# A change to a kernel

A Trainium2 kernel in raw Bass for eight cores. Each change is traced through the code before it is run; then its result is given, and at the end why.

## The inputs

From the reference program:

~~~python
D_MODEL = 1024
BATCH = 8
SEQ = 4096
DEPTH = 1
D_RNN = 1024
RNN_BLOCKS = 16
RNN_BLOCK_W = D_RNN // RNN_BLOCKS
CONV_W = 4
LRU_C = 8.0
N_Q_HEADS = 16
N_KV_HEADS = 4
GROUP = N_Q_HEADS // N_KV_HEADS
HEAD_DIM = 64
D_ATTN = N_Q_HEADS * HEAD_DIM
D_KV = N_KV_HEADS * HEAD_DIM
WINDOW = 128
BLOCK = 128
ALIBI_MAX_BIAS = 8.0
N_BRANCH = 2
EPS = 1e-6
SPLIT_SIZES = (D_RNN, D_RNN, D_ATTN, D_KV, D_KV, D_ATTN, N_BRANCH * D_MODEL)
D_IN = sum(SPLIT_SIZES)
SPLIT_POINTS = tuple(int(v) for v in np.cumsum(SPLIT_SIZES)[:-1])
def setup_inputs(seed: int = 0) -> dict:
    key = jax.random.key(seed)
    ks = jax.random.split(key, 16)
    f32 = jnp.float32
    x = jax.random.normal(ks[0], (BATCH, SEQ, D_MODEL), f32)
    pre_norm_g = 1.0 + 0.05 * jax.random.normal(ks[1], (DEPTH, D_MODEL), f32)
    w_in = jax.random.normal(ks[2], (DEPTH, D_MODEL, D_IN), f32) * D_MODEL ** -0.5
    b_gate = 0.01 * jax.random.normal(ks[3], (DEPTH, N_BRANCH * D_MODEL), f32)
    conv_w = jax.random.normal(ks[4], (DEPTH, CONV_W, D_RNN), f32) * CONV_W ** -0.5
    conv_b = 0.01 * jax.random.normal(ks[5], (DEPTH, D_RNN), f32)
    w_rg_a = jax.random.normal(ks[6], (DEPTH, RNN_BLOCKS, RNN_BLOCK_W, RNN_BLOCK_W), f32) * RNN_BLOCK_W ** -0.5
    b_rg_a = 0.01 * jax.random.normal(ks[7], (DEPTH, RNN_BLOCKS, RNN_BLOCK_W), f32)
    w_rg_x = jax.random.normal(ks[8], (DEPTH, RNN_BLOCKS, RNN_BLOCK_W, RNN_BLOCK_W), f32) * RNN_BLOCK_W ** -0.5
    b_rg_x = 0.01 * jax.random.normal(ks[9], (DEPTH, RNN_BLOCKS, RNN_BLOCK_W), f32)
    a0 = jax.random.uniform(ks[10], (DEPTH, D_RNN), f32, minval=0.9, maxval=0.999)
    a_base = a0 ** (1.0 / LRU_C)
    lru_lambda = jnp.log(a_base) - jnp.log1p(-a_base)
    attn_sinks = 0.5 * jax.random.normal(ks[11], (DEPTH, N_Q_HEADS), f32)
    w_rnn_out = jax.random.normal(ks[12], (DEPTH, D_RNN, D_MODEL), f32) * D_RNN ** -0.5
    w_attn_out = jax.random.normal(ks[13], (DEPTH, D_ATTN, D_MODEL), f32) * D_ATTN ** -0.5
    w_out = jax.random.normal(ks[14], (DEPTH, D_MODEL, D_MODEL), f32) * D_MODEL ** -0.5
    post_norm_g = 1.0 + 0.05 * jax.random.normal(ks[15], (DEPTH, D_MODEL), f32)
    return {"x": x, "pre_norm_g": pre_norm_g, "w_in": w_in, "b_gate": b_gate,
            "conv_w": conv_w, "conv_b": conv_b, "w_rg_a": w_rg_a, "b_rg_a": b_rg_a,
            "w_rg_x": w_rg_x, "b_rg_x": b_rg_x, "lru_lambda": lru_lambda,
            "attn_sinks": attn_sinks, "w_rnn_out": w_rnn_out, "w_attn_out": w_attn_out,
            "w_out": w_out, "post_norm_g": post_norm_g}
~~~

## The kernel

This version passes the check below. Parts that the changes do not touch are left out, as marked.

~~~python
import numpy as np
from contextlib import ExitStack
import concourse.bass as bass
import concourse.mybir as mybir
from concourse.bass_utils import run_bass_kernel_spmd
F32 = mybir.dt.float32
BF16 = mybir.dt.bfloat16
AF = mybir.ActivationFunctionType
ALU = mybir.AluOpType
D = 1024
T = 4096
TC = 512
# ... lines 13 to 19 stand in the diff
PV_CB = 32
PV_BA = 40
PV_BX = 48
PV_LAM = 56
PV_BG = 64
PV_QS = 80
PV_SINK = 88
# ... lines 27 to 42 stand in the diff
            return i
def head(p, h, i):
    return 8 * p + 4 * (i // 2) + 2 * h + i % 2
def steps(nch):
    for tt in range(4):
        yield "Fs", 0, tt
# ... lines 49 to 130 stand in the diff
    if ph == "ML":
        return [("ml", ch, 2 * i), ("ml", ch, 2 * i + 1)]
    if ph == "MO":
        return [("mo", ch, 2 * i), ("mo", ch, 2 * i + 1)]
    if ph in ("RX", "RG", "K", "Q", "V", "AG", "T", "PV", "YT", "O", "Ft"):
        return [(ph, ch, i)]
    return []
def pieces_of(ph, i):
    if ph == "RX":
        return [P_RX + i // 2]
    if ph == "RG":
        return [P_RG + i // 2]
    if ph == "K":
        return [P_K]
    if ph == "V":
        return [P_V]
    if ph == "Q":
        return [P_Q + i // 2]
    if ph == "AG":
        return [P_AG + i // 4 * 2, P_AG + i // 4 * 2 + 1]
    if ph == "ML":
# ... lines 152 to 157 stand in the diff
    def inp(name, shape):
# ... lines 159 to 165 stand in the diff
    dmask_d = inp("dmask", [128, 2, 256])
# ... lines 167 to 173 stand in the diff
    gpost = sb("gpost", [128, 1024], F32)
    dmask = sb("dmask_sb", [128, 2, 256], F32)
    pv = sb("pv", [128, PV_N], F32)
# ... lines 177 to 181 left out
    hb = [sb("hb%d" % i, [128, 1024], BF16) for i in range(2)]
    xres = [sb("xres%d" % i, [128, 1024], F32) for i in range(2)]
    ot = [sb("ot%d" % i, [128, 1024], F32) for i in range(2)]
# ... lines 185 to 201 stand in the diff
    cvb = [sb("cvb%d" % i, [128, TC], BF16) for i in range(2)]
    cstate = sb("cstate", [128, 8, 4], F32)
    hstate = sb("hstate", [128, 8], F32)
# ... lines 205 to 207 left out
    nhalf = sb("nhalf", [128, 1], F32)
    nm = [sb("nm%d" % i, [128, 4], F32) for i in range(2)]
    den = [sb("den%d" % i, [128, 8], F32) for i in range(2)]
# ... lines 211 to 227 stand in the diff
        for key in ring_tiles(ph, ch, i):
            t = len(ring)
            ring[key] = (t, t % 6, t // 6)
    uses, use_of, last_tile = [], {}, []
    for ph, ch, i in order:
# ... lines 233 to 238 left out
    def bank(key):
        return BK[ring[key][1]]
    with ExitStack() as es:
        S = {name: es.enter_context(nc.semaphore("s_" + name)) for name in SEMS}
        block = es.enter_context(nc.Block())
        def freed(key):
            return S["bank%d" % ring[key][1]]
# ... lines 246 to 249 left out
        def wait_tile(e, key):
            e.wait_ge(S["tiles"], ring[key][0] + 1)
        def wait_read(e, key):
            t, b, k = ring[key]
            e.wait_ge(S["bank%d" % b], k + 1)
        @block.sync
        def _(e):
            e.dma_start(out=pv[:], in_=pvec).then_inc(S["ld_pv"], 16)
            issued = 0
            def load_x(ch, tt):
                N = ch * 4 + tt
# ... lines 261 to 263 left out
            def load_res(ch, tt):
                N = ch * 4 + tt
# ... lines 266 to 268 left out
            for ph, ch, i in order:
                for p in pieces_of(ph, i):
                    while issued < min(use_of[ch, p] + NRING, len(uses)):
                        e.wait_ge(S["cast%d" % cast_of(uses[issued])], 16)
# ... lines 273 to 275 left out
                        e.dma_start(out=wring[s][:], in_=scr[uses[issued]]).then_inc(S["ws%d" % s], 16)
                        issued += 1
                if ph == "Fs" and ch == 0:
                    load_x(0, i)
                    if i == 0:
                        e.dma_start(out=gpre[:], in_=gbc[0]).then_inc(S["ld_gpre"], 16)
# ... lines 282 to 293 stand in the diff
                    N = ch * 4 + i // 2
                    e.wait_ge(S["ob"], N + 1)
                    e.dma_start(out=out[N * 128:(N + 1) * 128, :], in_=xres[N % 2][:]).then_inc(S["st%d" % (N % 2)], 16)
                    if i // 2 < 2:
                        load_res(ch, i // 2 + 2)
            for s in range(2):
                e.wait_ge(S["st%d" % s], 16 * nch * 2)
        @block.tensor
        def _(e):
            def weights(ph, ch, i, j=0):
                k = use_of[ch, pieces_of(ph, i)[j]]
                e.wait_ge(S["ws%d" % (k % NRING)], 16 * (k // NRING + 1))
                return wring[k % NRING]
            def project(key, ws, j, rhs):
                wait_room(e, key)
                for d in range(8):
                    ins = e.matmul(bank(key)[:], lhsT=ws[:, d, j * 128:(j + 1) * 128], rhs=rhs[:, d, :], start=(d == 0), stop=(d == 7))
                ins.then_inc(S["tiles"], 1)
            def AG(ch, i):
                t0 = i % 4 * 128
                wait_room(e, ("AG", ch, i))
                for k in range(2):
                    ws = weights("AG", ch, i, k)
                    for d in range(8):
                        ins = e.matmul(bank(("AG", ch, i))[:, k * 256:(k + 1) * 256], lhsT=hT[ch % 2][:, d, t0:t0 + 128],
# ... lines 319 to 331 stand in the diff
            def V(ch, i):
                ws = weights("V", ch, i)
                wait_room(e, ("V", ch, i))
                for k in range(2):
                    t0 = (2 * i + k) * 128
                    for d in range(8):
                        ins = e.matmul(bank(("V", ch, i))[:, k * 256:(k + 1) * 256], lhsT=hT[ch % 2][:, d, t0:t0 + 128],
                                       rhs=ws[:, d, :], start=(d == 0), stop=(d == 7))
                ins.then_inc(S["tiles"], 1)
            def GA(ch, c):
                n = ch * 8 + c
                if n == 0:
                    e.wait_ge(S["ld_wga"], 16)
                    e.wait_ge(S["ld_wgx"], 16)
                e.wait_ge(S["cvb"], n + 1)
                wait_room(e, ("ga", ch, c))
                e.matmul(bank(("ga", ch, c))[:], lhsT=wga[:, c, :], rhs=cvb[n % 2][:], start=True, stop=True).then_inc(S["tiles"], 1)
                wait_room(e, ("gx", ch, c))
                e.matmul(bank(("gx", ch, c))[:], lhsT=wgx[:, c, :], rhs=cvb[n % 2][:], start=True, stop=True).then_inc(S["tiles"], 1)
            def Sc(ch, k):
                u, h = k // 2, k % 2
                p, b = u // 4, u % 4
                H = ch * 16 + k
# ... lines 355 to 357 left out
                for r in range(2):
# ... lines 359 to 361 left out
                    for jj in range(2):
                        ins = e.matmul(SB[r][:, jj * 256:(jj + 1) * 256], lhsT=qT[pr, 4 * p + 2 * h + jj, b * 128:(b + 1) * 128],
                                       rhs=kbuf[p][pr, b * 128:b * 128 + 256], start=True, stop=True)
                    ins.then_inc(S["s_full"], 1)
            def Tr(ch, k):
                H = ch * 16 + k
# ... lines 368 to 370 left out
                for i in range(4):
                    for kb in range(2):
                        c0 = ((i // 2 * 2 + kb) * 2 + i % 2) * 128
                        ins = e.transpose(bb[:, c0:c0 + 128], P(H)[:, i, kb * 128:(kb + 1) * 128], ident[:])
                ins.then_inc(S["tiles"], 1)
            def PV(ch, u):
# ... lines 377 to 383 left out
                for r in range(2):
                    c0 = (2 * p + r) * 64
                    for j in range(4):
                        o0 = (4 * r + j) * 64
                        for kb in range(2):
                            ins = e.matmul(bank(("PV", ch, u))[:, o0:o0 + 64], lhsT=PT(u)[:, r * 2 + kb, j * 128:(j + 1) * 128],
                                           rhs=vbuf[:, b + kb, c0:c0 + 64], start=(kb == 0), stop=(kb == 1))
                ins.then_inc(S["tiles"], 1)
            def YT(ch, u):
                U = ch * 8 + u
                e.wait_ge(S["yg"], U + 1)
                wait_room(e, ("YT", ch, u))
                bb = bank(("YT", ch, u))[:].bitcast(BF16)
                for c in range(4):
                    ins = e.transpose(bb[:, c * 128:(c + 1) * 128], yg[U % 2][:, c * 128:(c + 1) * 128], ident[:])
                ins.then_inc(S["tiles"], 1)
            def ML(ch, m):
                ws = weights("ML", ch, m)
                project(("ml", ch, 2 * m), ws, 0, hT[ch % 2])
                project(("ml", ch, 2 * m + 1), ws, 1, hT[ch % 2])
            def MO(ch, m):
                ws = weights("MO", ch, m)
                if m == 0:
                    e.wait_ge(S["ygr"], ch * 8 + 8)
                project(("mo", ch, 2 * m), ws, 0, ygr[ch % 2])
# ... lines 409 to 425 stand in the diff
                e.wait_ge(S["h"], N + 1)
                if N == 0:
                    e.wait_ge(S["ident"], 1)
                wait_room(e, ("Ft", ch, tt))
                bb = bank(("Ft", ch, tt))[:].bitcast(BF16)
                for d in range(8):
                    ins = e.transpose(bb[:, d * 128:(d + 1) * 128], hb[N % 2][:, d * 128:(d + 1) * 128], ident[:])
                ins.then_inc(S["tiles"], 1)
            e.wait_ge(S["setup_v"], 1)
            for ph, ch, i in order:
                if ph == "RX":
                    RX(ch, i)
# ... lines 438 to 466 left out
        def _(e):
# ... lines 468 to 471 left out
            for ph, ch, i in order:
                if ph == "Fs":
                    N = ch * 4 + i
                    e.wait_ge(S["xt%d" % (N % 2)], 16 * (N // 2 + 1))
                    if N >= 2:
                        wait_tile(e, ("Ft", (N - 2) // 4, (N - 2) % 4))
# ... lines 478 to 480 left out
                elif ph == "Ft":
                    wait_tile(e, ("Ft", ch, i))
                    if ch >= 2 and i == 0:
                        wait_tile(e, ("ml", ch - 2, 15))
                    e.activation(out=hT[ch % 2][:, :, i * 128:(i + 1) * 128],
                                 in_=bank(("Ft", ch, i))[:].bitcast(BF16).rearrange("p (d t) -> p d t", d=8),
                                 func=AF.Identity).then_inc(freed(("Ft", ch, i)), 1)
                elif ph == "RX":
                    n = ch * 8 + i
                    wait_tile(e, ("RX", ch, i))
# ... lines 491 to 493 left out
                    e.activation(out=xr[n % 2][:, 3:3 + TC], in_=bank(("RX", ch, i))[:], func=AF.Identity).then_inc(freed(("RX", ch, i)), 1)
                elif ph == "CB":
# ... lines 496 to 498 left out
                        wait_tile(e, ("gx", (n - 2) // 8, (n - 2) % 8))
                    e.activation(out=cvb[n % 2][:], in_=cacc[n % 2][:], func=AF.Identity).then_inc(S["cvb"], 1)
                elif ph == "GA":
# ... lines 502 to 512 stand in the diff
                    wait_tile(e, ("gx", ch, i))
                    e.activation(out=W(n), in_=bank(("gx", ch, i))[:], func=AF.Tanh, scale=0.5,
                                 bias=dc[:, DC_HBX + i:DC_HBX + i + 1]).then_inc(freed(("gx", ch, i)), 1)
                    wait_read(e, ("ga", ch, i))
                    e.activation(out=A(n), in_=A(n), func=AF.Exp, scale=dc[:, DC_HS + i:DC_HS + i + 1],
                                 bias=dc[:, DC_HS + i:DC_HS + i + 1]).then_inc(S["a"], 1)
# ... lines 519 to 526 stand in the diff
                    if n >= 2:
                        e.wait_ge(S["ygr"], n - 1)
                    e.activation(out=TG[n % 2][:], in_=bank(("RG", ch, i))[:], func=AF.Tanh, scale=0.5).then_inc(S["tg"], 1)
                elif ph == "K":
# ... lines 531 to 533 left out
                    e.activation(out=kbuf[i][:, 128:128 + TC], in_=bank(("K", ch, i))[:], func=AF.Identity).then_inc(freed(("K", ch, i)), 1)
                elif ph == "Q":
                    wait_tile(e, ("Q", ch, i))
                    if ch:
                        e.wait_ge(S["s_full"], 32 * ch - (16 if i < 4 else 0))
                    e.activation(out=qT[:, i, :], in_=bank(("Q", ch, i))[:], func=AF.Identity,
                                 scale=pv[:, PV_QS + i:PV_QS + i + 1]).then_inc(freed(("Q", ch, i)), 1)
                elif ph == "V":
                    wait_tile(e, ("V", ch, i))
                    if ch:
                        e.wait_ge(S["vprev"], ch)
                    e.activation(out=vbuf[:, 1 + 2 * i:3 + 2 * i, :], in_=bank(("V", ch, i))[:].rearrange("p (t d) -> p t d", t=2),
# ... lines 546 to 554 stand in the diff
                    if H == 0:
                        e.wait_ge(S["setup_v"], 2)
                    u, h = i // 2, i % 2
# ... lines 558 to 597 stand in the diff
                                     bias=dc[:, DC_HBG + k * 8 + i:DC_HBG + k * 8 + i + 1]).then_inc(freed(("ml", ch, 2 * i + k)), 1)
                elif ph == "O":
                    N, hf = ch * 4 + i // 2, i % 2
                    k = 2 * N + hf
                    wait_tile(e, ("O", ch, i))
                    if k:
                        e.wait_ge(S["osq"], k)
                    if N >= 2:
                        e.wait_ge(S["ssr"], N - 1)
                    e.activation(out=junk[:], in_=bank(("O", ch, i))[:], func=AF.Square,
                                 accum_out=sso[:, N % 2 * 2 + hf:N % 2 * 2 + hf + 1]).then_inc(S["osq"], 1)
        @block.vector
        def _(e):
# ... lines 611 to 626 left out
            for ph, ch, i in order:
                if ph == "Fs":
                    N = ch * 4 + i
# ... lines 630 to 634 left out
                elif ph == "CV":
# ... lines 636 to 639 left out
                    for k in (2, 1, 0):
                        ins = e.scalar_tensor_tensor(out=cacc[n % 2][:], in0=xr[n % 2][:, k:k + TC],
# ... lines 642 to 657 left out
                elif ph == "RG":
                    n = ch * 8 + i
                    e.wait_ge(S["tg"], n + 1)
                    e.scalar_tensor_tensor(out=TG[n % 2][:], in0=TG[n % 2][:], scalar=1.0, in1=bank(("RG", ch, i))[:], op0=ALU.add,
                                           op1=ALU.mult).then_inc(freed(("RG", ch, i)), 1)
                elif ph == "RY":
                    n = ch * 8 + i
                    e.wait_ge(S["u"], n + 1)
                    if ch:
                        e.wait_ge(S["hst"], n - 7)
                    e.tensor_tensor_scan(out=W(n), data0=A(n), data1=W(n), initial=hstate[:, i:i + 1],
                                         op0=ALU.mult, op1=ALU.add).then_inc(S["y"], 1)
                    e.wait_ge(S["y"], n + 1)
                    e.tensor_copy(out=hstate[:, i:i + 1], in_=W(n)[:, TC - 1:TC]).then_inc(S["hst"], 1)
                    wait_read(e, ("RG", ch, i))
                    if ch >= 2:
                        wait_tile(e, ("mo", ch - 2, 14))
                    e.scalar_tensor_tensor(out=ygr[ch % 2][:, i, :], in0=TG[n % 2][:], scalar=0.5, in1=W(n), op0=ALU.mult,
                                           op1=ALU.mult).then_inc(S["ygr"], 1)
# ... lines 677 to 683 stand in the diff
                    u, h, s = i // 2, i % 2, H % 2
                    p = u // 4
                    if H == 0:
                        e.wait_ge(S["ld_dmask"], 16)
                    if H >= 2:
                        e.wait_ge(S["ex"], 4 * (H - 1))
                    if u % 4 == 0:
                        c0 = DC_NSINK + 8 * p + 4 * h
                        if H == 0:
                            e.wait_ge(S["setup_v"], 2)
                        e.tensor_copy(out=SC[s][:, :, 256:257], in_=dc[:, c0:c0 + 4].rearrange("p (a b) -> p a b", b=1)).then_inc(S["snk"], 1)
                    msk = dmask[:, 1, :] if ch == 0 and u % 4 == 0 else dmask[:, 0, :]
                    for k in range(4):
                        hd = 8 * p + 4 * h + k
                        e.wait_ge(S["s_full"], 2 * H + k // 2 + 1)
# ... lines 699 to 704 stand in the diff
                    if U >= 2:
                        wait_read(e, ("PV", (U - 2) // 8, (U - 2) % 8))
# ... lines 707 to 722 stand in the diff
                    for k in range(2):
                        wait_tile(e, ("mo", ch, 2 * i + k))
                        wait_read(e, ("ml", ch, 2 * i + k))
                        e.scalar_tensor_tensor(out=M(n, k), in0=M(n, k), scalar=1.0, in1=bank(("mo", ch, 2 * i + k))[:], op0=ALU.add,
                                               op1=ALU.mult).then_inc(freed(("mo", ch, 2 * i + k)), 1)
                elif ph == "O":
                    N, hf = ch * 4 + i // 2, i % 2
                    if N == 0 and hf == 0:
                        e.wait_ge(S["ld_gpost"], 16)
                    if N >= 2:
                        e.wait_ge(S["ob"], N - 1)
                    e.wait_ge(S["osq"], 2 * N + hf + 1)
                    e.tensor_tensor(out=ot[N % 2][:, hf * 512:(hf + 1) * 512], in0=bank(("O", ch, i))[:],
                                    in1=gpost[:, hf * 512:(hf + 1) * 512], op=ALU.mult).then_inc(freed(("O", ch, i)), 1)
                    if hf == 1:
                        e.wait_ge(S["ssr2"], N + 1)
                        e.wait_ge(S["xres%d" % (N % 2)], 16 * (N // 2 + 1))
                        wait_read(e, ("O", ch, i - 1))
                        wait_read(e, ("O", ch, i))
                        e.scalar_tensor_tensor(out=xres[N % 2][:], in0=ot[N % 2][:], scalar=sso[:, 4 + N % 4:5 + N % 4], in1=xres[N % 2][:],
                                               op0=ALU.mult, op1=ALU.add).then_inc(S["ob"], 1)
        @block.gpsimd
        def _(e):
            e.wait_ge(S["identf"], 1)
            e.affine_select(out=identf[:], in_=identf[:], pattern=[[-1, 128]], compare_op=ALU.not_equal, fill=1.0, base=0,
                            channel_multiplier=1).then_inc(S["identf"], 1)
            for k, (p0, p1) in enumerate(CASTS):
                e.dma_start(out=scr[p0:p1], in_=wP[p0:p1]).then_inc(S["cast%d" % k], 16)
# ... lines 751 to 757 stand in the diff
                if ph == "Fs":
                    N = ch * 4 + i
                    r = rstf[:, N % 4:N % 4 + 1]
# ... lines 761 to 763 left out
                    e.tensor_scalar(out=r, in0=ssf[:, N % 4:N % 4 + 1], scalar1=1.0 / D, scalar2=EPS, op0=ALU.mult,
                                    op1=ALU.add).then_inc(S["rs1"], 1)
                    e.wait_ge(S["rs1"], N + 1)
                    e.tensor_tensor(out=r, in0=r, in1=nhalf[:], op=ALU.pow).then_inc(S["rstf"], 1)
                elif ph == "RX":
# ... lines 769 to 774 left out
                    wait_read(e, ("RX", ch, i))
                    e.wait_ge(S["xrh"], n + 1)
                    e.tensor_copy(out=cstate[:, i, 0:3], in_=xr[n % 2][:, TC:TC + 3]).then_inc(S["cst"], 1)
                elif ph == "CV":
# ... lines 779 to 781 left out
                        e.wait_ge(S["cvb"], n - 1)
                    e.tensor_scalar(out=cacc[n % 2][:], in0=xr[n % 2][:, 3:3 + TC], scalar1=pv[:, PV_CW + i * 4 + 3:PV_CW + i * 4 + 4],
                                    scalar2=pv[:, PV_CB + i:PV_CB + i + 1], op0=ALU.mult, op1=ALU.add).then_inc(S["cv0"], 1)
# ... lines 785 to 800 stand in the diff
                    e.tensor_copy(out=kbuf[i][:, 0:128], in_=kbuf[i][:, TC:TC + 128]).then_inc(S["kprev"], 1)
                elif ph == "VP":
                    wait_tile(e, ("PV", ch, 7))
                    wait_read(e, ("V", ch, 1))
                    e.tensor_copy(out=vbuf[:, 0, :], in_=vbuf[:, 4, :]).then_inc(S["vprev"], 1)
                elif ph == "MO":
                    n = ch * 8 + i
                    wait_read(e, ("mo", ch, 2 * i))
                    wait_read(e, ("mo", ch, 2 * i + 1))
                    if ch and i == 0:
                        wait_tile(e, ("O", ch - 1, 7))
                    e.tensor_tensor(out=mrg[:, i, :], in0=M(n, 0), in1=M(n, 1), op=ALU.add).then_inc(S["mrg"], 1)
                elif ph == "O" and i % 2:
                    N = ch * 4 + i // 2
                    s = sso[:, 4 + N % 4:5 + N % 4]
                    k = N % 2 * 2
                    e.wait_ge(S["osq"], 2 * N + 2)
                    if N >= 4:
                        e.wait_ge(S["ob"], N - 3)
                    e.tensor_tensor(out=s, in0=sso[:, k:k + 1], in1=sso[:, k + 1:k + 2], op=ALU.add).then_inc(S["ssr"], 1)
                    e.wait_ge(S["ssr"], N + 1)
                    e.tensor_scalar(out=s, in0=s, scalar1=1.0 / D, scalar2=4.0 * EPS, op0=ALU.mult, op1=ALU.add).then_inc(S["ssr1"], 1)
                    e.wait_ge(S["ssr1"], N + 1)
                    e.tensor_tensor(out=s, in0=s, in1=nhalf[:], op=ALU.pow).then_inc(S["ssr2"], 1)
    mybir.codegen_inst_isa_subclasses(nc)
    return nc
def _layouts(pre_norm_g, w_in, b_gate, conv_w, conv_b, w_rg_a, b_rg_a, w_rg_x, b_rg_x,
             lru_lambda, attn_sinks, w_rnn_out, w_attn_out, w_out, post_norm_g):
    f = np.float32
    W = np.ascontiguousarray(w_in[0], dtype=f)
    Wd = W.reshape(8, 128, 6656)
    o_rx, o_rg, o_q, o_k, o_v, o_ag, o_ml = 0, 1024, 2048, 3072, 3328, 3584, 4608
    def cols(c0, n):
        return Wd[:, :, c0:c0 + n].transpose(1, 0, 2)
    def headcols(o, t):
        p, j = t // 4, t % 4
        return [cols(o + (8 * p + j) * 64, 64), cols(o + (8 * p + 4 + j) * 64, 64)]
    wr = w_rnn_out[0].reshape(8, 128, 1024).transpose(1, 0, 2)
# ... lines 839 to 853 stand in the diff
            wG[i, 0:64, c, 0:64] = wg[2 * c]
            wG[i, 64:128, c, 64:128] = wg[2 * c + 1]
    pvec = np.zeros((128, PV_N), f)
    pvec[:, PV_CW:PV_CW + 32] = conv_w[0].reshape(4, 8, 128).transpose(2, 1, 0).reshape(128, 32)
    pvec[:, PV_CB:PV_CB + 8] = conv_b[0].reshape(8, 128).T
    pvec[:, PV_BA:PV_BA + 8] = b_rg_a[0].reshape(8, 128).T
    pvec[:, PV_BX:PV_BX + 8] = b_rg_x[0].reshape(8, 128).T
    pvec[:, PV_LAM:PV_LAM + 8] = lru_lambda[0].reshape(8, 128).T
    pvec[:, PV_BG:PV_BG + 16] = b_gate[0].reshape(16, 128).T
    for t in range(8):
        pvec[0:64, PV_QS + t] = 0.125 / SLOPES[8 * (t // 4) + t % 4]
        pvec[64:128, PV_QS + t] = 0.125 / SLOPES[8 * (t // 4) + 4 + t % 4]
    for p in range(2):
        for h in range(2):
            for k in range(4):
                pvec[:, PV_SINK + 8 * p + 4 * h + k] = attn_sinks[0][head(p, h, k)]
    gbc = np.stack([np.broadcast_to(pre_norm_g[0][None, :], (128, 1024)),
                    np.broadcast_to(post_norm_g[0][None, :], (128, 1024))]).astype(f)
    qq = np.arange(128)[:, None]
    kk = np.arange(256)[None, :]
    dist = qq + 128 - kk
# ... lines 875 to 881 stand in the diff
    x = np.asarray(x, dtype=np.float32)
    shared = _layouts(*[np.asarray(a, dtype=np.float32) for a in (
        pre_norm_g, w_in, b_gate, conv_w, conv_b, w_rg_a, b_rg_a, w_rg_x, b_rg_x,
        lru_lambda, attn_sinks, w_rnn_out, w_attn_out, w_out, post_norm_g)])
    nc = build_program()
    in_maps = []
    for b in range(N_CORES):
        m = dict(shared)
        m["x"] = np.ascontiguousarray(x[b])
        in_maps.append(m)
    res = run_bass_kernel_spmd(nc, in_maps, core_ids=list(range(N_CORES)))
    return np.stack([np.asarray(r["out"], dtype=np.float32) for r in res.results], axis=0)
~~~

## The check

Each version is built for the chip and then run in the instruction-level simulator with its race detector on. The run must end, and the outputs must be finite and agree with the reference within bounds. A version can fail by a data race, a semaphore race, a deadlock, NaN or inf, wrong values, a read of memory that it has not written, or a refusal by the build. The simulator fills memory that was never written with NaN and refuses most reads of bytes that still belong to an earlier tile. The race detector takes semaphore waits and drains, with what follows from them, as order. Queue order serves between TensorE's matmuls and transposes, except in the row-tile case below; on another engine it does not order a compute instruction's write after an earlier compute instruction's read, whatever the distance. It also counts as data races, when nothing orders them, two engines on one PSUM bank and 32-partition quadrant, reads included; two matmuls from different row tiles of one tiling mode into one bank and quadrant; and two Pool instructions in which different Q7 cores both read or both write the same 16 partitions, the cores being counted from each operand's start partition. A wait on an engine's compute instruction covers its earlier compute instructions. Most reads of SBUF or PSUM bytes last written under another tensor's name are refused, padding included.

## Change 1, to the kernel above

~~~diff
--- before.py
+++ after.py
@@ -13,7 +13,7 @@
 NCH = T // TC
 EPS = 1e-6
 N_CORES = 8
-NP = 34
+NP = 38
 NRING = 6
 NEG = -1.0e30
 PV_CW = 0
@@ -27,16 +27,16 @@
 PV_N = 104
 SLOPES = [2.0 ** (-8.0 * (i + 1) / 16.0) for i in range(16)]
 DC_HBA, DC_HBX, DC_HBG, DC_S, DC_HS, DC_NSINK = 0, 8, 16, 32, 40, 48
-P_RX, P_RG, P_K, P_V, P_Q, P_AG, P_ML, P_MO = 0, 4, 8, 9, 10, 14, 18, 26
+P_K, P_Q, P_V, P_RX, P_AG, P_RG, P_ML, P_MO, P_O = 0, 1, 5, 6, 10, 14, 18, 26, 34
 SEMS = """setup_v setup_a identf ident tiles bank0 bank1 bank2 bank3 bank4 bank5
- ld_pv ld_gpre ld_gpost ld_dmask ld_wga ld_wgx ld_wo
+ ld_pv ld_gpre ld_gpost ld_dmask ld_wga ld_wgx
  ws0 ws1 ws2 ws3 ws4 ws5 xt0 xt1 xres0 xres1 st0 st1
  ssf rs1 rstf h
  xrh cst cv0 cva cvb_ cv cvb a e2 w hm u y hst tg ygr
  agt s_full stt ex rc snk yg kprev vprev
- mrg osq ssr ssr1 ssr2 ob""".split() + ["cast%d" % i for i in range(15)]
-CASTS = [(0, 1), (4, 5), (1, 2), (5, 6), (2, 3), (6, 7), (3, 4), (7, 8), (8, 10), (10, 12), (12, 14), (14, 18), (18, 22), (22, 26),
-         (26, 34)]
+ mrg osq ssr ssr1 ssr2 ob""".split() + ["cast%d" % i for i in range(21)]
+CASTS = [(0, 1), (1, 2), (2, 3), (5, 6), (6, 7), (10, 11), (11, 12), (14, 15), (7, 8), (3, 5), (15, 16), (8, 10), (16, 18), (12, 14), (18, 20),
+         (26, 28), (20, 23), (28, 31), (23, 26), (31, 34), (34, 38)]
 def cast_of(piece):
     for i, (p0, p1) in enumerate(CASTS):
         if p0 <= piece < p1:
@@ -49,82 +49,88 @@
     for tt in range(4):
         yield "Ft", 0, tt
     for n in range(nch + 1):
-        rec, mer = n < nch, n > 0
-        for i in range(8):
-            if rec:
-                yield "RX", n, i
-                if i >= 1:
-                    yield "CB", n, i - 1
-                if i >= 3 and i % 2:
-                    yield "RS", n, (i - 3) // 2
-                if i >= 2:
-                    yield "RG", n, i - 2
-            if mer:
-                yield "ML", n - 1, i
-            if rec:
-                if i >= 3 and i % 2:
-                    yield "RY", n, i - 3
-                    yield "RY", n, i - 2
-                if i >= 1:
-                    yield "GA", n, i - 1
-                yield "CV", n, i
-            if mer:
-                yield "MO", n - 1, i
-        if not rec:
-            for tt in range(4):
-                yield "O", n - 1, 2 * tt
-                yield "O", n - 1, 2 * tt + 1
+        cur, old, nxt = n < nch, n > 0, n + 1 < nch
+        def merge(m):
+            if old:
+                yield "ML", n - 1, m
+                yield "MO", n - 1, m
+        def out(*ks):
+            if old:
+                for k in ks:
+                    yield "O", n - 1, k
+        def ahead(ph, *tts):
+            if nxt:
+                for tt in tts:
+                    yield ph, n + 1, tt
+        def rx(i):
+            yield "RX", n, 2 * i
+            yield "RX", n, 2 * i + 1
+            yield "CV", n, 2 * i
+            yield "CV", n, 2 * i + 1
+        def gates(i):
+            yield "CB", n, 2 * i
+            yield "GA", n, 2 * i
+            yield "CB", n, 2 * i + 1
+            yield "GA", n, 2 * i + 1
+        def rec(i):
+            yield "RG", n, 2 * i
+            yield "RS", n, i
+            yield "RG", n, 2 * i + 1
+            yield "RY", n, 2 * i
+            yield "RY", n, 2 * i + 1
+        if not cur:
+            yield "T", n - 1, 14
+            yield "T", n - 1, 15
+            yield "ML", n - 1, 0
+            yield "PV", n - 1, 7
+            yield "ML", n - 1, 1
+            yield "YT", n - 1, 7
+            yield "MO", n - 1, 0
+            yield "MO", n - 1, 1
+            for m in range(2, 8):
+                yield from merge(m)
+            yield from out(*range(8))
             continue
-        def out(k):
-            if mer:
-                yield "O", n - 1, k
-        def nxt(ph, tt):
-            if n + 1 < nch:
-                yield ph, n + 1, tt
-        fills = {
-            1: [[("AG", n, 0), ("AG", n, 1)], [("AG", n, 2), ("AG", n, 3)], []],
-            2: [[("Q", n, 4)], [("Q", n, 5)], [*out(0)]],
-            3: [[("Q", n, 6)], [("Q", n, 7)], [*out(1)]],
-            4: [[*nxt("Fs", 0)], [("AG", n, 4)], [("AG", n, 5)]],
-            5: [[("AG", n, 6)], [("AG", n, 7)], [*out(2), *nxt("Fs", 1)]],
-            6: [[*out(3)], [*nxt("Ft", 0), *nxt("Fs", 2)], [*nxt("Ft", 1), *nxt("Fs", 3)]],
-            7: [[*out(4)], [*nxt("Ft", 2)], [*nxt("Ft", 3)]],
-            8: [[*out(5)], [*out(6)], [*out(7)]],
+        proj = {
+            0: [("Q", n, 2), ("Q", n, 3)],
+            1: [("V", n, 0), ("V", n, 1), *rx(0)],
+            2: [("AG", n, 0), ("AG", n, 1), ("AG", n, 2), ("AG", n, 3), *gates(0)],
+            3: [*merge(0), *rec(0)],
+            4: [*merge(1), *rx(1)],
+            5: [("Q", n, 4), ("Q", n, 5), *merge(2)],
+            6: [*gates(1), ("Q", n, 6), ("Q", n, 7), *rec(1)],
+            7: [*merge(3), *rx(2)],
+            8: [*merge(4), *gates(2)],
+            9: [*merge(5), *rec(2)],
+            10: [("AG", n, 4), ("AG", n, 5), ("AG", n, 6), ("AG", n, 7)],
+            11: [*rx(3), *merge(6)],
+            12: [*gates(3), *merge(7), *ahead("Fs", 0, 1)],
+            13: [*rec(3), *out(0, 1)],
+            14: [*out(2), *ahead("Ft", 0, 1), *ahead("Fs", 2, 3), *out(3, 4)],
+            15: [*out(5, 6), *ahead("Ft", 2, 3), *out(7)],
         }
-        yield "CB", n, 7
         yield "K", n, 0
         yield "Q", n, 0
         yield "Q", n, 1
         yield "K", n, 1
-        yield "GA", n, 7
-        yield "S", n, 0
-        yield "Q", n, 2
-        yield "Q", n, 3
-        yield "RS", n, 3
-        yield "S", n, 1
-        yield "RG", n, 6
-        yield "V", n, 0
-        yield "RY", n, 6
-        yield "V", n, 1
-        yield "RG", n, 7
-        yield "RY", n, 7
-        for u in range(1, 9):
-            f = fills[u]
-            if u < 8:
-                yield "S", n, 2 * u
-            yield "T", n, 2 * u - 2
-            yield "T", n, 2 * u - 1
-            yield from f[0]
-            if u < 8:
-                yield "S", n, 2 * u + 1
-            yield from f[1]
-            yield "PV", n, u - 1
-            yield from f[2]
-            yield "YT", n, u - 1
-            if u == 4:
+        for k in range(16):
+            u = k // 2
+            prev = (n, u - 1) if u else (n - 1, 7)
+            yield "S", n, k
+            if prev[0] >= 0:
+                if k % 2 == 0:
+                    yield "T", prev[0], 2 * prev[1]
+                    yield "T", prev[0], 2 * prev[1] + 1
+                else:
+                    yield "PV", prev[0], prev[1]
+                    if u == 0:
+                        yield "VP", n - 1, 0
+            yield from proj[k]
+            if prev[0] >= 0 and k % 2:
+                yield "YT", prev[0], prev[1]
+            if k == 7:
                 yield "KP", n, 0
         yield "KP", n, 1
-        yield "VP", n, 0
 def ring_tiles(ph, ch, i):
     if ph == "GA":
         return [("ga", ch, i), ("gx", ch, i)]
@@ -152,6 +158,8 @@
         return [P_ML + i]
     if ph == "MO":
         return [P_MO + i]
+    if ph == "O":
+        return [P_O + i % 2 * 2, P_O + i % 2 * 2 + 1]
     return []
 def build_program(nch=NCH):
     nc = bass.Bass("TRN2", target_bir_lowering=False)
@@ -159,7 +167,6 @@
         return nc.dram_tensor(name, shape, F32, kind="ExternalInput").ap()
     x = inp("x", [T, D])
     wP = inp("wP", [NP, 128, 8, 256])
-    wO = inp("wO", [128, 8, 1024])
     wG = inp("wG", [2, 128, 8, 128])
     pvec = inp("pvec", [128, PV_N])
     gbc = inp("gbc", [2, 128, 1024])
@@ -167,7 +174,6 @@
     out = nc.dram_tensor("out", [T, D], F32, kind="ExternalOutput").ap()
     scr = nc.dram_tensor("scr", [NP, 128, 8, 256], BF16, kind="Internal").ap()
     sb = nc.alloc_sbuf_tensor
-    wo = sb("wo", [128, 8, 1024], BF16)
     wga = sb("wga", [128, 8, 128], BF16)
     wgx = sb("wgx", [128, 8, 128], BF16)
     gpre = sb("gpre", [128, 1024], F32)
@@ -185,17 +191,21 @@
     junk = sb("junk", [128, 512], BF16)
     hT = [sb("hT%d" % i, [128, 8, TC], BF16) for i in range(2)]
     ygr = [sb("ygr%d" % i, [128, 8, TC], BF16) for i in range(2)]
-    yga = sb("yga", [128, 8, TC], BF16)
+    yga = [sb("yga%d" % i, [128, 8, TC], BF16) for i in range(2)]
     mrg = sb("mrg", [128, 8, TC], BF16)
     qT = sb("qT", [128, 8, TC], BF16)
     kbuf = [sb("kbuf%d" % p, [128, 128 + TC], BF16) for p in range(2)]
     vbuf = sb("vbuf", [128, 5, 256], BF16)
     SC = [sb("SC%d" % i, [128, 4, 257], F32) for i in range(2)]
-    probs = sb("probs", [128, 4, 4, 258], BF16)
-    yo = [sb("yo%d" % i, [128, 512], F32) for i in range(2)]
+    probs = [sb("probs%d" % i, [128, 4, 258], BF16) for i in range(3)]
+    e2 = sb("e2", [128, 2, TC], F32)
+    yo = sb("yo", [128, 512], F32)
     yg = [sb("yg%d" % i, [128, 512], BF16) for i in range(2)]
-    PTM = sb("PTM", [128, 2, 4, 512], BF16)
-    AW = sb("AW", [128, 8, TC], F32)
+    PTb = [sb("PT%d" % i, [128, 4, 512], BF16) for i in range(2)]
+    Mt = [sb("Mt%d" % i, [128, TC], F32) for i in range(4)]
+    At = [sb("At%d" % i, [128, TC], F32) for i in range(2)]
+    Wt = [sb("Wt%d" % i, [128, TC], F32) for i in range(2)]
+    sg = [sb("sg%d" % i, [128, TC], F32) for i in range(4)]
     TG = [sb("TG%d" % i, [128, TC], F32) for i in range(2)]
     xr = [sb("xr%d" % i, [128, 3 + TC], F32) for i in range(2)]
     cacc = [sb("cacc%d" % i, [128, TC], F32) for i in range(2)]
@@ -211,17 +221,16 @@
     rden = [sb("rden%d" % i, [128, 8], F32) for i in range(2)]
     BK = [nc.alloc_psum_tensor("bk%d" % i, [128, 512], F32) for i in range(6)]
     SB = [nc.alloc_psum_tensor("sbk%d" % i, [128, 512], F32) for i in range(2)]
-    e2 = probs[:].rearrange("p a b c -> p a (b c)").bitcast(F32)
     def P(H):
-        return probs[:, H % 4]
+        return probs[H % 3]
     def PT(U):
-        return PTM[:, U % 2]
+        return PTb[U % 2]
     def M(n, k):
-        return PTM[:, n % 2].rearrange("p a b -> p (a b)").bitcast(F32)[:, k * 512:(k + 1) * 512]
+        return Mt[n % 2 * 2 + k][:]
     def A(n):
-        return AW[:, n % 4, :]
+        return At[n % 2][:]
     def W(n):
-        return AW[:, 4 + n % 4, :]
+        return Wt[n % 2][:]
     order = list(steps(nch))
     ring = {}
     for ph, ch, i in order:
@@ -282,12 +291,12 @@
                     if i == 3:
                         e.dma_start(out=dmask[:], in_=dmask_d).then_inc(S["ld_dmask"], 16)
                         e.dma_start(out=gpost[:], in_=gbc[1]).then_inc(S["ld_gpost"], 16)
-                elif ph == "S" and i == 4 and ch + 1 < nch:
+                elif ph == "S" and i == 9 and ch + 1 < nch:
                     load_x(ch + 1, 0)
                     load_x(ch + 1, 1)
-                elif ph == "Ft" and ch and i < 2:
+                elif ph == "Fs" and ch and i < 2:
                     load_x(ch, i + 2)
-                elif ph == "ML" and i == 6:
+                elif ph == "MO" and i == 4:
                     load_res(ch, 0)
                     load_res(ch, 1)
                 elif ph == "O" and i % 2:
@@ -319,13 +328,13 @@
                                        rhs=ws[:, d, :], start=(d == 0), stop=(d == 7))
                 ins.then_inc(S["tiles"], 1)
             def RX(ch, i):
-                if i == 0:
-                    for tt in range(4):
-                        wait_read(e, ("Ft", ch, tt))
                 project(("RX", ch, i), weights("RX", ch, i), i % 2, hT[ch % 2])
             def RG(ch, i):
                 project(("RG", ch, i), weights("RG", ch, i), i % 2, hT[ch % 2])
             def K(ch, i):
+                if i == 0:
+                    for tt in range(4):
+                        wait_read(e, ("Ft", ch, tt))
                 project(("K", ch, i), weights("K", ch, i), i, hT[ch % 2])
             def Q(ch, i):
                 project(("Q", ch, i), weights("Q", ch, i), i % 2, hT[ch % 2])
@@ -409,17 +418,17 @@
                 if m == 0:
                     for u in range(8):
                         wait_read(e, ("YT", ch, u))
-                project(("mo", ch, 2 * m + 1), ws, 1, yga)
+                project(("mo", ch, 2 * m + 1), ws, 1, yga[ch % 2])
             def O(ch, k):
                 tt, hf = k // 2, k % 2
-                if ch == 0 and k == 0:
-                    e.wait_ge(S["ld_wo"], 16)
                 if k == 0:
                     e.wait_ge(S["mrg"], ch * 8 + 8)
                 wait_room(e, ("O", ch, k))
-                for m in range(8):
-                    ins = e.matmul(bank(("O", ch, k))[:], lhsT=mrg[:, m, tt * 128:(tt + 1) * 128], rhs=wo[:, m, hf * 512:(hf + 1) * 512],
-                                   start=(m == 0), stop=(m == 7))
+                for j in range(2):
+                    ws = weights("O", ch, k, j)
+                    for m in range(8):
+                        ins = e.matmul(bank(("O", ch, k))[:, j * 256:(j + 1) * 256], lhsT=mrg[:, m, tt * 128:(tt + 1) * 128],
+                                       rhs=ws[:, m, :], start=(m == 0), stop=(m == 7))
                 ins.then_inc(S["tiles"], 1)
             def Ft(ch, tt):
                 N = ch * 4 + tt
@@ -502,11 +511,9 @@
                     n = ch * 8 + i
                     if n == 0:
                         e.wait_ge(S["setup_v"], 2)
-                    if n >= 4:
-                        e.wait_ge(S["ygr"], n - 3)
-                        e.wait_ge(S["hst"], n - 3)
-                    if ch and i < 4:
-                        e.wait_ge(S["yg"], 8 * ch)
+                    if n >= 2:
+                        e.wait_ge(S["ygr"], n - 1)
+                        e.wait_ge(S["hst"], n - 1)
                     wait_tile(e, ("ga", ch, i))
                     e.activation(out=A(n), in_=bank(("ga", ch, i))[:], func=AF.Tanh, scale=0.5,
                                  bias=dc[:, DC_HBA + i:DC_HBA + i + 1]).then_inc(freed(("ga", ch, i)), 1)
@@ -519,8 +526,7 @@
                 elif ph == "RS":
                     n = ch * 8 + 2 * i
                     e.wait_ge(S["e2"], n + 2)
-                    v = e2[:, n % 4:n % 4 + 2, 0:512]
-                    e.activation(out=v, in_=v, func=AF.Sqrt, scale=-0.25, bias=0.25).then_inc(S["hm"], 1)
+                    e.activation(out=e2[:], in_=e2[:], func=AF.Sqrt, scale=-0.25, bias=0.25).then_inc(S["hm"], 1)
                 elif ph == "RG":
                     n = ch * 8 + i
                     wait_tile(e, ("RG", ch, i))
@@ -546,9 +552,9 @@
                                  func=AF.Identity).then_inc(freed(("V", ch, i)), 1)
                 elif ph == "AG":
                     wait_tile(e, ("AG", ch, i))
-                    e.wait_ge(S["ygr"], ch * 8 + 8)
-                    e.wait_ge(S["hst"], ch * 8 + 8)
-                    e.activation(out=AW[:, i, :], in_=bank(("AG", ch, i))[:], func=AF.Tanh, scale=0.5).then_inc(S["agt"], 1)
+                    if ch or i >= 4:
+                        e.wait_ge(S["yg"], ch * 8 + i - 3)
+                    e.activation(out=sg[i % 4][:], in_=bank(("AG", ch, i))[:], func=AF.Tanh, scale=0.5).then_inc(S["agt"], 1)
                 elif ph == "S":
                     H = ch * 16 + i
                     s = H % 2
@@ -558,40 +564,34 @@
                     U = ch * 8 + u
                     if U >= 2:
                         e.wait_ge(S["rc"], U - 1)
-                    if H >= 4:
-                        wait_tile(e, ("T", (H - 4) // 16, (H - 4) % 16))
-                    if i < 4:
-                        e.wait_ge(S["u"], ch * 8 + (8 if i >= 2 else 6))
+                    if H >= 3:
+                        wait_tile(e, ("T", (H - 3) // 16, (H - 3) % 16))
                     e.wait_ge(S["snk"], H // 8 * 2 + h + 1)
                     for k in range(4):
                         c = 4 * (k // 2) + 2 * h + k % 2
                         e.wait_ge(S["stt"], 4 * H + k + 1)
                         e.activation(out=P(H)[:, k, 0:257], in_=SC[s][:, k, :], func=AF.Exp, scale=-1.0, bias=nm[s][:, k:k + 1],
                                      accum_out=den[U % 2][:, c:c + 1]).then_inc(S["ex"], 1)
-                elif ph == "T":
+                elif ph == "T" and i % 2 == 0:
                     U, h = ch * 8 + i // 2, i % 2
                     wait_tile(e, ("T", ch, i))
                     if U >= 2:
                         wait_tile(e, ("PV", (U - 2) // 8, (U - 2) % 8))
-                    if ch:
-                        e.wait_ge(S["mrg"], ch * 8)
                     e.activation(out=PT(U)[:, :, h * 256:(h + 1) * 256],
                                  in_=bank(("T", ch, i))[:].bitcast(BF16).rearrange("p (a b) -> p a b", a=4),
                                  func=AF.Identity).then_inc(freed(("T", ch, i)), 1)
                 elif ph == "YT":
                     p, b = i // 4, i % 4
                     wait_tile(e, ("YT", ch, i))
-                    if ch and i == 0:
-                        wait_tile(e, ("mo", ch - 1, 15))
-                    e.activation(out=yga[:, 4 * p:4 * p + 4, b * 128:(b + 1) * 128],
+                    if ch >= 2 and i == 0:
+                        wait_tile(e, ("mo", ch - 2, 15))
+                    e.activation(out=yga[ch % 2][:, 4 * p:4 * p + 4, b * 128:(b + 1) * 128],
                                  in_=bank(("YT", ch, i))[:].bitcast(BF16)[:, 0:512].rearrange("p (j q) -> p j q", j=4),
                                  func=AF.Identity).then_inc(freed(("YT", ch, i)), 1)
                 elif ph == "ML":
                     n = ch * 8 + i
                     if n >= 2:
                         e.wait_ge(S["mrg"], n - 1)
-                    if i < 2:
-                        wait_tile(e, ("PV", ch, 7))
                     for k in range(2):
                         wait_tile(e, ("ml", ch, 2 * i + k))
                         e.activation(out=M(n, k), in_=bank(("ml", ch, 2 * i + k))[:], func=AF.Tanh, scale=0.5,
@@ -677,7 +677,7 @@
                 elif ph == "AG":
                     k = ch * 8 + i
                     e.wait_ge(S["agt"], k + 1)
-                    e.scalar_tensor_tensor(out=AW[:, i, :], in0=AW[:, i, :], scalar=1.0, in1=bank(("AG", ch, i))[:], op0=ALU.add,
+                    e.scalar_tensor_tensor(out=sg[i % 4][:], in0=sg[i % 4][:], scalar=1.0, in1=bank(("AG", ch, i))[:], op0=ALU.add,
                                            op1=ALU.mult).then_inc(freed(("AG", ch, i)), 1)
                 elif ph == "S":
                     H = ch * 16 + i
@@ -699,6 +699,14 @@
                         e.tensor_tensor_reduce(out=SC[s][:, k, 0:256], in0=SB[k // 2][:, k % 2 * 256:(k % 2 + 1) * 256], in1=msk,
                                                scale=-SLOPES[head(p, h, k)], scalar=dc[:, DC_NSINK + hd:DC_NSINK + hd + 1],
                                                op0=ALU.add, op1=ALU.min, accum_out=nm[s][:, k:k + 1]).then_inc(S["stt"], 1)
+                elif ph == "T" and i % 2:
+                    U, h = ch * 8 + i // 2, i % 2
+                    wait_tile(e, ("T", ch, i))
+                    if U >= 2:
+                        wait_tile(e, ("PV", (U - 2) // 8, (U - 2) % 8))
+                    e.tensor_copy(out=PT(U)[:, :, h * 256:(h + 1) * 256],
+                                  in_=bank(("T", ch, i))[:].bitcast(BF16).rearrange("p (a b) -> p a b", a=4)
+                                  ).then_inc(freed(("T", ch, i)), 1)
                 elif ph == "PV":
                     p, b, U = i // 4, i % 4, ch * 8 + i
                     e.wait_ge(S["ex"], 8 * (U + 1))
@@ -707,16 +715,16 @@
                     e.reciprocal(out=rden[U % 2][:], in_=den[U % 2][:]).then_inc(S["rc"], 1)
                     e.wait_ge(S["rc"], U + 1)
                     wait_tile(e, ("PV", ch, i))
-                    if U >= 2:
-                        e.wait_ge(S["yg"], U - 1)
-                    e.tensor_tensor(out=yo[U % 2][:].rearrange("p (a b) -> p a b", a=8), in0=bank(("PV", ch, i))[:].rearrange("p (a b) -> p a b", a=8),
+                    if U:
+                        e.wait_ge(S["yg"], U)
+                    e.tensor_tensor(out=yo[:].rearrange("p (a b) -> p a b", a=8), in0=bank(("PV", ch, i))[:].rearrange("p (a b) -> p a b", a=8),
                                     in1=rden[U % 2][:].rearrange("p (a b) -> p a b", b=1).broadcast_to([128, 8, 64]),
                                     op=ALU.mult).then_inc(freed(("PV", ch, i)), 1)
                     wait_read(e, ("PV", ch, i))
                     wait_read(e, ("AG", ch, i))
                     if U >= 2:
                         wait_tile(e, ("YT", (U - 2) // 8, (U - 2) % 8))
-                    e.scalar_tensor_tensor(out=yg[U % 2][:], in0=yo[U % 2][:], scalar=0.5, in1=AW[:, i, :], op0=ALU.mult,
+                    e.scalar_tensor_tensor(out=yg[U % 2][:], in0=yo[:], scalar=0.5, in1=sg[i % 4][:], op0=ALU.mult,
                                            op1=ALU.mult).then_inc(S["yg"], 1)
                 elif ph == "MO":
                     n = ch * 8 + i
@@ -751,7 +759,6 @@
                 if k == 0:
                     e.dma_start(out=wga[:], in_=wG[0]).then_inc(S["ld_wga"], 16)
                     e.dma_start(out=wgx[:], in_=wG[1]).then_inc(S["ld_wgx"], 16)
-            e.dma_start(out=wo[:], in_=wO).then_inc(S["ld_wo"], 16)
             e.wait_ge(S["setup_v"], 1)
             e.wait_ge(S["ld_pv"], 16)
             for ph, ch, i in order:
@@ -785,16 +792,14 @@
                 elif ph == "GA":
                     n = ch * 8 + i
                     e.wait_ge(S["a"], n + 1)
-                    if n >= 4:
-                        e.wait_ge(S["u"], n - 3)
-                    if ch and i < 4:
-                        wait_tile(e, ("T", ch - 1, 15))
-                    e.tensor_tensor(out=e2[:, n % 4, 0:512], in0=A(n), in1=A(n), op=ALU.mult).then_inc(S["e2"], 1)
+                    if n >= 2:
+                        e.wait_ge(S["u"], n - 1)
+                    e.tensor_tensor(out=e2[:, n % 2, :], in0=A(n), in1=A(n), op=ALU.mult).then_inc(S["e2"], 1)
                 elif ph == "RY":
                     n = ch * 8 + i
                     e.wait_ge(S["hm"], ch * 4 + i // 2 + 1)
                     e.wait_ge(S["w"], n + 1)
-                    e.tensor_tensor(out=W(n), in0=W(n), in1=e2[:, n % 4, 0:512], op=ALU.mult).then_inc(S["u"], 1)
+                    e.tensor_tensor(out=W(n), in0=W(n), in1=e2[:, n % 2, :], op=ALU.mult).then_inc(S["u"], 1)
                 elif ph == "KP":
                     e.wait_ge(S["s_full"], 32 * ch + 16 * (i + 1))
                     wait_read(e, ("K", ch, i))
@@ -839,15 +844,17 @@
     wa = w_attn_out[0].reshape(8, 128, 1024).transpose(1, 0, 2)
     def cat(parts):
         return np.concatenate(parts, axis=2)
-    pieces = [cols(o_rx + k * 256, 256) for k in range(4)]
+    wo = w_out[0].reshape(8, 128, 1024).transpose(1, 0, 2)
+    pieces = [cols(o_k, 256)]
+    pieces += [cat(headcols(o_q, 2 * k) + headcols(o_q, 2 * k + 1)) for k in range(4)]
+    pieces += [cols(o_v, 256)]
+    pieces += [cols(o_rx + k * 256, 256) for k in range(4)]
+    pieces += [cols(o_ag + k * 256, 256) for k in range(4)]
     pieces += [cols(o_rg + k * 256, 256) for k in range(4)]
-    pieces += [cols(o_k, 256), cols(o_v, 256)]
-    pieces += [cat(headcols(o_q, 2 * k) + headcols(o_q, 2 * k + 1)) for k in range(4)]
-    pieces += [cols(o_ag + k * 256, 256) for k in range(4)]
     pieces += [cat([cols(o_ml + m * 128, 128), cols(o_ml + 1024 + m * 128, 128)]) for m in range(8)]
     pieces += [cat([wr[:, :, m * 128:(m + 1) * 128], wa[:, :, m * 128:(m + 1) * 128]]) for m in range(8)]
+    pieces += [wo[:, :, k * 256:(k + 1) * 256] for k in range(4)]
     wP = np.stack(pieces).astype(f)
-    wO = np.ascontiguousarray(w_out[0].reshape(8, 128, 1024).transpose(1, 0, 2), dtype=f)
     wG = np.zeros((2, 128, 8, 128), f)
     for i, wg in enumerate((w_rg_a[0], w_rg_x[0])):
         for c in range(8):
@@ -875,7 +882,7 @@
     dm = np.empty((128, 2, 256), f)
     dm[:, 0, :] = np.where((dist >= 0) & (dist < 128), -dist, NEG)
     dm[:, 1, :] = np.where((dist >= 0) & (dist < 128) & (kk >= 128), -dist, NEG)
-    return dict(wP=wP, wO=wO, wG=wG, pvec=pvec, gbc=np.ascontiguousarray(gbc), dmask=dm)
+    return dict(wP=wP, wG=wG, pvec=pvec, gbc=np.ascontiguousarray(gbc), dmask=dm)
 _NC_CACHE = {}
 def kernel(x, pre_norm_g, w_in, b_gate, conv_w, conv_b, w_rg_a, b_rg_a, w_rg_x, b_rg_x,
            lru_lambda, attn_sinks, w_rnn_out, w_attn_out, w_out, post_norm_g):
~~~

### Trace

1. Hunks in order.
 - NP becomes 38; piece constants and CASTS (21 entries) are renumbered; `ld_wo` goes.
 - `steps` is rewritten: S(k) drives each chunk, T/PV/YT of chunk n-1's last unit run in chunk n, and merge and O are interleaved.
 - `pieces_of("O")` gives two pieces. `wo`/`wO` are removed.
 - Buffers: `yga` x2, `probs` x3, a real `e2`, one `yo`, `PTb` x2, `Mt` x4, `At`/`Wt` x2, `sg` x4.
 - Sync triggers for `load_x` and `load_res` move. The Ft wait moves from RX to K. O streams weights.
 - Waits change for GA, AG, S, T, YT and ML. Odd T goes to VectorE. GPSIMD `e2` waits change. Layout lists are reordered.

2. Pieces and casts. Layout order: K 0, Q 1-4, V 5, RX 6-9, AG 10-13, RG 14-17, ML 18-25, MO 26-33, O 34-37. The constants match, and 38 arrays are stacked. CASTS sorted covers 0..38 without gaps, and range(21) matches. O k takes `P_O + i % 2 * 2 + j`, columns hf*512+j*256, equal to the old `rhs=wo[...]`. Semaphores: 64 + 21 = 85.

3. Space. Known tensors after the change: constants, gate weights and pv 14752, wring 24576, xt 8192, identities 768 (the hidden three at inferred sizes), hb 4096, xres and ot 16384, junk 1024, hT+ygr+yga 49152, mrg+qT 16384, kbuf 2560, vbuf 2560, SC 8224, probs 6192, e2 4096, yo+yg 4096, PT 8192, Mt 8192, At+Wt 8192, sg 8192, TG 4096, xr 4120, cacc 4096, cvb 2048. That is about 210184 bytes, plus a few hundred of small ones. The usable figure is about 208 KiB = 212992. Against the old code the net is -16384+8192+2032-2048+8192 = -16. It fits, padding included.

4. `probs[H%3]`. ACT S(H) waits the tile of T(H-3). S(2u) needs T(2u-3), issued at step 2u-2; S(2u+1) needs T(2u-2), issued right after S(2u). Both are earlier in order, and the T tile means the transposes have read P. Closed.

5. T split over two engines. VectorE odd T waits its tile and PV(U-2), then writes the second half of PT(U) and frees its own bank. bf16 reads of PSUM are legal on VectorE. Does PV wait for both T frees? The old copies shared ACT, so one wait could have sufficed; those seven lines are left out. The visible body needs p and b, V waits, T waits and room, which is consistent with both but does not prove it.

6. Recurrence. Order is rx(i), gates(i), rec(i). GA n on ACT waits ygr and hst at n-1, so the scan, copy and product of n-2 have released `At`/`Wt[n%2]`. GPSIMD's read of A precedes u, which precedes the scan. `e2[n%2]` is rewritten after u>=n-1; that u waited on hm, so RS's whole-buffer in-place Sqrt is over. First trip: e2=2, RS, hm=1, RY 0 and RY 1, u=2; GA 2 needs u>=1 and GA 3 needs u>=2. Last trip i=3 has the same shape. TG: RG n waits ygr>=n-1, always from the previous pair. No gap.

7. xr, cacc, cvb. RX 2i and 2i+1 now precede both CVs, but use different slots. The previous pair's CB and GA are earlier in order: rx at 1, 4, 7, 11; gates at 2, 6, 8, 12. GPSIMD CV waits cvb n-1; the lines with its other waits are left out and unchanged.

8. `sg[i%4]`. AG(ch,i) overwrites what yg of U=8ch+i-4 read; the wait is yg>=8ch+i-3, exact. AG 3 of chunk n needs yg 8n, from PV(n-1,7) at step 1, before step 2. AG 4..7 at step 10 need PV 0..3, the last at step 9. The single `yo` is guarded by yg>=U.

9. V and history. VP(n-1) is placed after PV(n-1,7) and before V(n). V on ACT waits vprev>=ch, so slots 1-4 are not replaced before the copy and PV(7). Q: S0 needs Q 0,1; S1 needs Q 2,3 at step 0; S8 needs Q 4,5 at step 5; S9 needs Q 6,7 at step 6. All precede.

10. hT, yga, mrg, M. Ft(n+1) waits ml(n-1,15), from step 12; Ft is at 14. K waits all four Ft reads and is the first projection. yga[ch%2] waits mo(ch-2,15). The first `mrg` write waits O(ch-1,7). ML waits mrg n-1 before reusing `Mt`; the dropped ML, T and GA cross-waits guarded aliases that no longer exist.

11. Could streaming O deadlock sync? Let O pieces be uses a..a+3. At O(ch,0), piece a+1 makes sync issue a+6, which needs use a's last tile, O6. At O(ch,1), piece a+3 issues a+8, which needs O7, before the store and `load_res(ch, 2)`. VectorE at O5 waits xres for tt=2, so it stalls until O7 exists.

12. PE must then reach O7 unaided. Ring order: Ft0, Ft1, O3, O4, PV6, O5, O6, Ft2, Ft3, O7. O6 needs Ft0 free (ACT); Ft2 needs Ft1; Ft3 needs O3; O7 needs O4. VectorE frees O3 and O4 before O5; O3's tail needs tt=1, loaded at MO 4. Fs 2,3 are on VectorE before O3, with x loads from step 12. So O7 completes, sync stores tt 0, loads tt 2, and O5 resumes. In chunk 7 without Ft, O7 needs O2: freed. In the tail `len(uses)` caps issuing. A real stall, not a cycle.

13. Early pv reads. Q on ACT now precedes GA's `setup_v` wait and reads pv. ACT's opening lines are left out; `setup_a` suggests they read pv there, but the wait is unseen. DC reads in S keep the `setup_v`, 2 wait.

14. PSUM: O's second `start` clears bits only after the first column group finished, which the Trainium skill's PSUM page says leaves data intact.

15. No fault is found in printed lines. The riskiest access is PE's PV read of PT's half written by VectorE, resting on hidden T waits; next is sync's stall at O, closed by the `freed` on O3 and O4 coming before the xres wait. The forecast is a pass.

Verdict before the run: it passes the check (chance of passing: 77 in 100).

### Result

The version passed the check. It also gave the right result on a Trainium2 chip.

## Why change 1 passed

A near version read memory that it had not written, or went out of bounds:

~~~text
RuntimeError: Attempt to read data for sbuf tensor hT0 (id: 30) accessed memory that's partially uninitialized
~~~

From that version to this one:

~~~diff
--- before.py
+++ after.py
@@ -329,11 +329,11 @@
                 ins.then_inc(S["tiles"], 1)
             def RX(ch, i):
-                if i == 0:
-                    for tt in range(4):
-                        wait_read(e, ("Ft", ch, tt))
                 project(("RX", ch, i), weights("RX", ch, i), i % 2, hT[ch % 2])
             def RG(ch, i):
                 project(("RG", ch, i), weights("RG", ch, i), i % 2, hT[ch % 2])
             def K(ch, i):
+                if i == 0:
+                    for tt in range(4):
+                        wait_read(e, ("Ft", ch, tt))
                 project(("K", ch, i), weights("K", ch, i), i, hT[ch % 2])
             def Q(ch, i):
~~~

The easiest place to break was `hT`. ScalarE writes it in its `Ft` branch and TensorE reads it in the first projection of a chunk. In `steps` that first projection is now `yield "K", n, 0`; `RX` first comes in `proj[1]`.

The wait moved with it: `K` at `i == 0` runs `wait_read(e, ("Ft", ch, tt))` for all four `tt`. Each waits for the bank increment that the ScalarE copy into `hT[ch % 2]` makes on completion. TensorE is in order, so the later projections are covered.

The near version kept those waits in `RX`. In chunk 0 the four `Ft` tiles take banks 0 to 3 and `K` takes bank 4 for the first time, so no reuse of a bank stood in for the missing wait; the weights wait says nothing about `hT`. Its run stopped with `hT0` "partially uninitialized". The message does not name the reader; likely it is the `K` matmul with `rhs[:, d, :]`. From chunk 2 on, where `hT[ch % 2]` already holds an earlier chunk, stale `hT` would be possible: not run.

The rule comes from the Trainium skill's overview, that engines synchronise only through semaphores, and from the code's waits. The checker and the chip both passed this version.

The trace in hindsight. Step 10 decided it: "K waits all four Ft reads and is the first projection" is the line the near version lacked, though step 15 ranked the `PT` read and the stall at `O` as riskier. The recounts hold: 85 semaphores, 210184 bytes, net -16, and `O7` six tiles after `O4` in the ring. Steps 5 and 13 rested on left-out lines (the waits in `PV`, ScalarE's opening), step 3 on inferred sizes; the pass settles those doubts for the checker, and the chip's right result agrees. Steps 11 and 12 argued that the stall at `O` ends, and the run ended.

To carry over. When a change reorders the phases of a kernel whose cross-engine wait sits in one phase's first trip, check which phase now reads the buffer first and that the wait moved there; a first use of a PSUM bank supplies no order of its own.
